# A change to a kernel

A Trainium2 kernel in raw Bass. Each change is traced through the code before it is run; then its result is given, and at the end why.

## The inputs

From the reference program:

~~~python
D_MODEL = 1024
BATCH = 1
SEQ = 512
DEPTH = 2
CHUNK = 64
N_MIXERS = 2
RWKV_HEAD = 64
RWKV_HEADS = D_MODEL // RWKV_HEAD
DECAY_LORA = 64
AAA_LORA = 64
MV_LORA = 32
GATE_LORA = 160
GN_EPS = 64e-5
CONV_WIDTH = 31
FFN_CONV_WIDTH = 3
D_FF = 2816
MEM_TOKENS = 256
XATTN_HEADS = 4
XATTN_HEAD_DIM = D_MODEL // XATTN_HEADS
NORM_EPS = 1e-6
LN_EPS = 1e-5
DEPTH_2 = 1
Q_BLOCK = 128
GLA_HEADS = 4
GLA_DK = 64
GLA_DV = 128
GLA_LOWRANK = 16
GLA_TAU = 16.0
FOX_HEADS = 8
FOX_HD = 64
CONV_W = 3
EPS = 1e-6
GLA_WIDTH = GLA_HEADS * GLA_DV
FOX_WIDTH = FOX_HEADS * FOX_HD
IN_SPLITS = (GLA_HEADS * GLA_DK, GLA_HEADS * GLA_DK, GLA_WIDTH, GLA_WIDTH, GLA_LOWRANK,
             FOX_WIDTH, FOX_WIDTH, FOX_WIDTH, FOX_HEADS, D_MODEL, D_MODEL)
IN_COLS = sum(IN_SPLITS)
IN_OFFSETS = tuple(int(v) for v in np.cumsum(IN_SPLITS)[:-1])
_drawn_inputs = setup_inputs
def setup_inputs(seed=0):
    out = dict(first_inputs(seed))
    for name, value in second_inputs(seed + 1).items():
        if name != "x":
            out[name + "_2"] = value
    return out
def setup_inputs(seed=0):
    import zlib
    import numpy as np
    out = dict(_drawn_inputs(seed))
    spreads = {}
    factors = {'mem_norm_g': 4.211,
     'norm_xattn_g': 6.365,
     'rwkv_w1': 2.908,
     'rwkv_w2': 2.832,
     'rwkv_ln_b': 3.326,
     'conv_b_in': 4.234,
     'conv_ln_b': 4.352,
     'conv_b_out': 2.736,
     'norm_mix_g_2': 3.566,
     'gla_alpha_b_2': 3.462,
     'gla_out_norm_g_2': 8.0,
     'fox_q_norm_g_2': 8.0,
     'fox_k_norm_g_2': 8.0,
     'gate_b_2': 3.801,
     'norm_ffn_g_2': 12.033,
     'conv_b_2': 16.646,
     'norm_final_g_2': 7.821}
    for name, (base, spread) in spreads.items():
        noise = np.random.default_rng([zlib.crc32(name.encode()), seed]).standard_normal(out[name].shape)
        drawn = base * np.exp(spread * noise) if base else spread * noise
        out[name] = __import__('jax').numpy.asarray(drawn.astype(out[name].dtype))
    for name, factor in factors.items():
        out[name] = (out[name] * factor).astype(out[name].dtype)
    return out
~~~

## The kernel

This version passes the check below. Parts that the changes do not touch are left out, as marked.

~~~python
from contextlib import ExitStack
import numpy as np
import concourse.bass as bass
from concourse import mybir
F32 = mybir.dt.float32
F32R = mybir.dt.float32r
ALU = mybir.AluOpType
ACT = mybir.ActivationFunctionType
AX = mybir.AxisListType
P = 128
D = 1024
KT = D // P
T = 512
MEM = 256
FF = 2816
FT = FF // P
BLOCKS = 8
SLOTS = 4
CH = 64
NCH = T // CH
CONVW = 31
HALF = 256
PETAPS = 7
ODD = 2
# ... lines 25 to 60 left out
NPAR = _c
def constants():
    i = np.arange(P)
# ... lines 64 to 70 stand in the diff
            (ss // 16 == tt // 16) & (tt < ss),
            (ss // 32 == tt // 32) & (ss // 16 != tt // 16) & (tt < ss),
            (ss // 32 != tt // 32) & (tt < ss),
            ss < tt, ss <= tt, ss == tt]
    scan = np.broadcast_to(f(np.arange(T) % CH != 0)[None, :], (P, T))
    prep = np.zeros((P, 4, 8), np.float32)
# ... lines 77 to 86 left out
    negsel = np.zeros((P, 8, P), np.float32)
    for h in range(8):
        negsel[32 + h, h, :] = -1
    return {
        "c_common": common,
        "c_prep": prep.reshape(P, -1),
        "c_core": np.concatenate([f(m) for m in core], 1),
# ... lines 94 to 100 stand in the diff
        self.eng, self.sem, self.base, self.n, self.at = eng, sem, 0, 0, None
    def step(self, ins):
        ins.then_inc(self.sem, 1)
        self.n += 1
    def wait(self, back=0):
        v = self.base + self.n - back
        self.eng.wait_ge(self.sem, v if self.at is None else self.at + v)
    def enter(self, i, stride):
        self.base, self.n, self.at = self.base + self.n, 0, i * stride
    def leave(self, rounds, stride):
        assert self.n == stride, (self.n, stride)
        self.base, self.n, self.at = self.base + stride * rounds, 0, None
class Placed:
    def __init__(self, first, count, others):
        self.first, self.count, self.others = first, count, others
    def __getitem__(self, key):
        return (self.first if key[1] < self.count else self.others)[key]
class Plan:
    def __init__(self):
        self.total, self.first = {}, {}
    def take(self, stage, **counts):
        for what, n in counts.items():
            self.first[stage, what] = self.total.get(what, 0)
            self.total[what] = self.first[stage, what] + n
    def norm(self, stage, split=True):
        n = KT if split else 0
        self.take(stage, sq=KT, rstd=1, split=n, val=n)
    def __call__(self, stage, what):
        return self.first[stage, what]
def build_program(nc, dram):
    plan = Plan()
# ... lines 132 to 136 left out
    for stage, n in (("ka", 3), ("lora_w", 1), ("kb", 2), ("lora_a", 1), ("kc", 3), ("gate_in", 2), ("w2a2", 16),
                     ("r", 8), ("v", 8), ("g2", 8), ("o", 8)):
        plan.take(stage, tile=n)
# ... lines 140 to 149 left out
            plan.take("cin", tile=16)
# ... lines 151 to 168 left out
    plan.take("fox_norm", sq=8)
    plan.take("gla", sq=4, split=4)
    plan.take("fox", split=4)
    plan.take("branch", tile=16, full=8, split=KT, val=KT)
    plan.take("out2", tile=8, x=KT)
    plan.norm("norm_ffn2")
    plan.take("norm_ffn2", total=1)
# ... lines 176 to 181 stand in the diff
        def size(shape):
            return 4 * int(np.prod(shape[1:]))
        def at(name, shape, dtype, offset):
            assert offset + size(shape) <= nc.sbuf_usable_end, (name, offset)
            return nc.alloc_sbuf_tensor_at(name, shape, dtype, offset=offset)
        def place(name, shape, dtype=F32):
            t = at(name, shape, dtype, cursor[0])
            cursor[0] += (size(shape) + 31) // 32 * 32
            return t
        def sem(name):
            return ctx.enter_context(nc.semaphore(name))
# ... lines 193 to 195 left out
        xt_at = cursor[0]
        xt = place("xt", [P, KT, T + 1])
        act_at = cursor[0]
        act_odd = place("act_odd", [P, KT, T], F32R)
        cursor[0] += 16384 + 256
        uph, upl = (at("up" + n, [P, KT, T], F32R, act_at + 160 + 16384 * j) for j, n in enumerate("hl"))
# ... lines 202 to 217 stand in the diff
            return xt[:, k, 1:T + 1]
        def pc(name, k=0):
            c = k + PCOL[name]
            return par[:, c:c + 1] if isinstance(c, int) else par[:, bass.ds(c, 1)]
        cursor[0] = zone
        seqs = place("seqs", [P, 5, 16, 4, CH])
# ... lines 224 to 249 left out
        c_core = place("c_core", [P, 7, CH])
# ... lines 251 to 254 left out
        c_post = at("c_post", [P, 5, P], F32, yx_at)
# ... lines 256 to 258 left out
        cursor[0] = zone
# ... lines 260 to 264 left out
        cursor[0] = zone + 32768
# ... lines 266 to 271 left out
        cursor[0] = yx_at + 2048
        meml = place("meml", [P, KT, MEM], F32R)
        meml_end = cursor[0]
        headh = Placed(at("head_odd", [P, KT, T], F32R, meml_end + 352), ODD,
                       at("headh", [P, KT, T], F32R, meml_end + 512))
        headl = at("headl", [P, KT, T], F32R, zone + 32768)
        cursor[0] = zone
# ... lines 279 to 285 stand in the diff
        cursor[0] = zone + 49152
        ub = place("ub", [P, KT, T])
        glu = place("glu", [P, KT, T])
        cursor[0] = meml_end
        gp = place("gp", [P, KT, T + CONVW - 1])
        diag = [place("diag1", [P, PETAPS, P])]
        cursor[0] = zone + 24576
# ... lines 293 to 295 left out
        cursor[0] = zone
# ... lines 297 to 328 left out
        bank = [psum[:, i, :] for i in range(8)]
# ... lines 330 to 346 left out
        omu_ready, h_ready, part_ready = sem("omu_ready"), sem("h_ready"), sem("part_ready")
        sq_ready, sq_used = sem("sq_ready"), sem("sq_used")
# ... lines 349 to 355 stand in the diff
        bsel_in, kss_ready, rn_ready, bsel_mm, kk_ready = (
            sem(n) for n in ("bsel_in", "kss_ready", "rn_ready", "bsel_mm", "kk_ready"))
# ... lines 358 to 386 left out
        SC = 2
        def numbered(names, per=1, first=()):
# ... lines 389 to 463 left out
        def _(pe):
            pe.sem_inc(units_used, UC)
            pe.sem_inc(sq_used, SC)
            pe.sem_inc(bonus_mm, SC)
# ... lines 468 to 482 left out
            def part(stage, k):
                pe.wait_ge(lo_ready, plan(stage, "split") + k + 1 + SC)
            def dense(stage, source, hi, lo, n=T, units=None, skip=0, also=None):
                u0, t0 = UNIT0[stage] + skip, plan(stage, "tile") + skip
                with pe.Fori(0, (units or dict(STREAM)[stage]) // SLOTS) as i:
                    for s in range(SLOTS):
                        split_unit(i * SLOTS + (u0 + s))
                        free_bank(i * SLOTS + (t0 + s))
                        for k in range(KT):
                            if s == 0:
                                part(source, k)
                            mm = product(bank[(t0 + s) % 4][:, 0:n], (u0 + s) % SLOTS, k,
                                         hi[:, k, 0:n], lo[:, k, 0:n], k == 0, k == KT - 1, rest=rest_at(hi, k))
                        mm.then_inc(units_used, 1)
                        if also:
                            also(i, s)
            def apart(t):
                pe.transpose(bank[t % 4][:, 0:P], ident, ident)
            def tile(stage, j, source, hi, lo, n=T, behind_plain=False):
                u, t = UNIT0[stage] + j, plan(stage, "tile") + j
                split_unit(u)
                free_bank(t)
                if behind_plain:
                    apart(t)
                for k in range(KT):
                    part(source, k)
# ... lines 509 to 514 stand in the diff
            def down(stage, source, hi, lo):
                u0, t0 = UNIT0[stage], plan(stage, "tile")
                with pe.Fori(0, 2) as i:
                    for s in range(4):
                        free_bank(i * 4 + (t0 + s))
                        for k in range(FT):
# ... lines 521 to 525 left out
                            mm = product(bank[(t0 + s) % 4][:, :], (u0 + j) % SLOTS, k % BLOCKS,
                                         hi[:, k, :], lo[:, k, :], k == 0, k == FT - 1)
                            if k % BLOCKS == BLOCKS - 1 or k == FT - 1:
                                mm.then_inc(units_used, 1)
            def norm_sum(stage, n=T):
                for k in range(KT):
                    pe.wait_ge(sq_ready, plan(stage, "sq") + k + 1)
# ... lines 533 to 542 stand in the diff
                mixed("ka", j, "k")
            pe.wait_ge(h_ready, KT)
            mixed("lora_w", 0, "w")
# ... lines 546 to 563 left out
            def knorm_sum(j):
                pe.wait_ge(sq_ready, plan("knorm", "sq") + j + 1)
                pe.matmul(psum[0:8, 4 + j // 4, :], selk[:, j % 4, :], key_square(j), start=(j % 4 == 0),
                          stop=(j % 4 == 3)).then_inc(sq_used, 1)
# ... lines 568 to 804 left out
            def variance(k):
# ... lines 806 to 808 left out
                pe.matmul(bank[6 + k % 2], blk64, sq[:, k % 2, :], start=True, stop=True).then_inc(var_pe, 1)
# ... lines 810 to 843 left out
            def values_by_token(l):
                for mt in range(2):
                    for c in range(2):
                        for j in range(4):
                            ins = pe.transpose(bank[4 + 2 * mt + c][:, j * P:(j + 1) * P],
                                               vals[:, 4 * c + j, mt * P:(mt + 1) * P], ident)
# ... lines 850 to 856 stand in the diff
                values_by_token(0)
            def attention(l):
# ... lines 859 to 869 left out
                if l == 0:
# ... lines 871 to 874 left out
                    for j in range(4, 8):
                        tile("q0", j, "norm_x0", acth, actl)
                        if j == 5:
# ... lines 878 to 886 stand in the diff
                    scores(0)
                    for j in range(5, 8):
                        tile("q1", j, "norm_x1", headh, headl)
# ... lines 890 to 915 left out
                tile(f"xo{l}", 0, f"heads{l}", headh, headl, behind_plain=True)
                for j in range(1, KT):
                    tile(f"xo{l}", j, f"heads{l}", headh, headl)
# ... lines 919 to 931 stand in the diff
                def taps(k):
                    pe.wait_ge(diag_ready, k - 1)
# ... lines 934 to 940 left out
                def mean(k0, k1):
                    for k in range(k0, k1):
                        pe.wait_ge(u_ready, max(k + 1, 6))
# ... lines 944 to 951 stand in the diff
                    taps(k)
                    for j in (4 + 2 * k, 5 + 2 * k):
                        tile("cin", j, "norm_conv", acth, actl)
# ... lines 955 to 965 left out
            def hybrid():
# ... lines 967 to 970 left out
                pe.matmul(bank[5][:, :], ones, acc_y[:, :], start=True, stop=True).then_inc(sum_mm, 1)
# ... lines 972 to 1184 left out
        def _(act):
            act.sem_inc(evacuated, UC)
            chain = Chain(act, act_chain)
            def hold():
                act.sem_inc(act_held, 1)
# ... lines 1190 to 1216 left out
            def x_is_ready(stage):
                return lambda k: act.wait_ge(x_ready, k + (plan(stage, "x") + 1 + SC))
# ... lines 1219 to 1225 left out
            def mix_high(name, k0, k1):
                to = mixh[MIX_TO[name]]
                for k in range(k0, k1):
                    m = MIXES.index(name) * KT + k
                    act.wait_ge(val_ready, plan("mixk", "val") + m + 1)
                    act.activation(to[:, k, :], mixed_value(m), ACT.Identity).then_inc(hi_ready, 1)
                    if m + 2 < len(MIXES) * KT:
                        mix_part(m + 2)
            def high_part(stage, to, n=T, count=KT):
                g0, v0 = plan(stage, "split"), plan(stage, "val")
                with act.Fori(0, count // 2) as i:
                    for s in range(2):
                        act.wait_ge(val_ready, i * 2 + (v0 + s + 1))
                        hold()
                        act.activation(to[:, i * 2 + s, 0:n], tmp[:, (g0 + s) % 2, 0:n],
                                       ACT.Identity).then_inc(hi_ready, 1)
# ... lines 1242 to 1256 left out
            def deltas(stage, skip=0, count=8):
                x0 = plan(stage, "x") + skip
                with act.Fori(0, count // 4) as i:
                    for s in range(4):
# ... lines 1261 to 1267 stand in the diff
                def half(i):
                    for s in range(4):
                        for j in range(per - 1):
                            weight_high(UNIT0[stage] + s * per + j + SLOTS, i, 4 * per)
                        act.wait_ge(x_ready, i * 4 + (x0 + s + 1 + SC))
                        act.sem_inc(evacuated, 1)
                        act.wait_ge(val_ready, i * 4 + (v0 + s + 1))
                        hold()
                        act.activation(h[:, i * 4 + s, :], tmp[:, (g0 + s) % 2, :], ACT.Identity).then_inc(hi_ready, 1)
                        for j in range(n):
                            act.wait_ge(sq_used, i * (4 * n) + (sq0 + n * s + j + 1))
# ... lines 1279 to 1289 stand in the diff
                    half(1)
# ... lines 1291 to 1296 stand in the diff
                    for u in range(u0 + 3 * m + SLOTS, u0 + 3 * m + 2 + SLOTS):
                        if u < UNITS:
# ... lines 1299 to 1301 left out
                    act.wait_ge(sq_used, sq0 + m + 1)
# ... lines 1303 to 1305 left out
                for h in range(2):
# ... lines 1307 to 1309 left out
                    act.wait_ge(sq_used, sq0 + KT - 2 + SC)
                    act.activation(sq[:, 1, n], x(KT - 1)[:, n], ACT.Square).then_inc(sq_ready, 1)
                    act.wait_ge(sum_mm, plan("last", "total") + h + 1)
# ... lines 1313 to 1316 left out
            def total_rms(norm, n=T, to=rstd):
                act.wait_ge(sum_mm, plan(norm, "total") + 1)
# ... lines 1319 to 1321 left out
            for k in range(KT):
                act.wait_ge(x_in[k // 2], 16)
                act.wait_ge(sq_used, plan("norm0", "sq") + k + 1)
                act.activation(sq[:, k % 2, :], x(k), ACT.Square).then_inc(sq_ready, 1)
            act.activation(tmp[:, 0, 0:1], b_eps, ACT.Ln)
            act.wait_ge(sum_mm, plan("norm0", "total") + 1)
# ... lines 1328 to 1341 left out
            act.dma_start(selk[:, :, :], dram["c_prep"].rearrange("p (k h) -> p k h", k=4)).then_inc(selk_in, 16)
# ... lines 1343 to 1491 left out
            def post_high(k):
                act.wait_ge(val_ready, v0 + k + 1)
                act.activation(acth[:, k, :], tmp[:, (g0 + k) % 2, :], ACT.Identity).then_inc(hi_ready, 1)
# ... lines 1495 to 1516 left out
            def squares(norm, k, source):
                act.wait_ge(sq_used, plan(norm, "sq") + k + 1)
                act.activation(sq[:, k % 2, 0:source.shape[1]], source, ACT.Square).then_inc(sq_ready, 1)
            def added_o(j):
                act.wait_ge(x_ready, plan("o", "x") + j + 1 + SC)
# ... lines 1522 to 1531 left out
            for k in range(4):
                if k == 1:
                    added_o(3)
                squares("norm_x0", k, x(k))
# ... lines 1536 to 1541 stand in the diff
                    for s in range(4):
                        act.wait_ge(units_used, i * 4 + (u0 + s + 1 + UC))
                        hold()
                        act.activation(to(i * 4 + skip + s), bank_of(t0 + s)[:, 0:n], func).then_inc(evacuated, 1)
# ... lines 1546 to 1553 left out
            def memory_side():
# ... lines 1555 to 1563 left out
                for j in range(4, 16):
                    kv_tile(j)
                    if j < 12:
                        act.wait_ge(val_ready, v0 + j - 3)
                        act.activation(acth[:, j - 4, :], stream_value(j - 4), ACT.Identity).then_inc(hi_ready, 1)
                    if j == 4:
                        act.wait_ge(lo_ready, plan("norm_mem0", "split") + KT + SC)
# ... lines 1571 to 1573 left out
            def attention(l):
                def exps(h):
                    act.wait_ge(smax_ready, 4 * l + h + 1)
                    for tt in range(4):
                        ins = act.activation(prob[:, h % 2, tt, :],
                                             bank[4 + tt // 2][:, (tt % 2) * MEM:(tt % 2 + 1) * MEM], ACT.Exp,
                                             bias=snegm[:, h, tt:tt + 1], scale=1.0 / 16,
# ... lines 1581 to 1594 left out
                for h in range(4):
# ... lines 1596 to 1599 left out
                    for j in range(2 * h, 2 * h + 2):
                        t = plan(f"heads{l}", "tile") + j
                        act.wait_ge(tile_full, plan(f"heads{l}", "full") + j + 1)
                        act.wait_ge(lo_ready, g0 + j + 1)
# ... lines 1604 to 1610 stand in the diff
                g0, v0 = plan(up, "split"), plan(up, "val")
                per = 2 if l < 2 else 1
                with act.Fori(0, FT // 2) as i:
                    for s in range(4):
                        weight_high(UNIT0[up] + s + SLOTS, i)
                    for s in range(2):
                        act.wait_ge(conv_ready, i * (2 * per) + (c0 + per * s + 1 + UC))
                        act.activation(sg[:, s, :], cg[:, s, :],
                                       ACT.Silu if l < 2 else ACT.Gelu_apprx_tanh).then_inc(gate_ready, 1)
                    for s in range(2):
                        act.wait_ge(val_ready, i * 2 + (v0 + s + 1))
                        hold()
                        act.activation(hidh[:, i * 2 + s, :], tmp[:, (g0 + s) % 2, :],
                                       ACT.Identity).then_inc(hi_ready, 1)
# ... lines 1625 to 1630 left out
            def convolution():
                act.wait_ge(x_ready, plan("down0", "x") + KT + SC)
# ... lines 1633 to 1636 left out
                def sigmoid(k):
                    act.wait_ge(evacuated, plan("cin", "tile") + 2 * k + 2 + UC)
                    act.activation(glu[:, k, :], glu[:, k, :], ACT.Sigmoid,
                                   bias=pc("conv_b_in", k + KT)).then_inc(sig_ready, 1)
# ... lines 1641 to 1650 left out
                def convolved(k):
                    act.wait_ge(tap_ready, k + 1)
                    act.activation(ub[:, k, :], bank[4 + k % 4], ACT.Identity, bias=pc("conv_dw_b", k)).then_inc(u_ready, 1)
# ... lines 1654 to 1718 left out
            def hybrid():
# ... lines 1720 to 1823 left out
                def fox_exps(h):
# ... lines 1825 to 1827 left out
                    for qt in range(4):
# ... lines 1829 to 1832 left out
                        ins = act.activation(fp[:, h % 2, FOX_OFF[qt]:FOX_OFF[qt] + n], bank[b][:, o:o + n], ACT.Exp,
                                             bias=fneg[:, h, qt:qt + 1], accum_out=fsum[:, h, qt:qt + 1])
# ... lines 1835 to 1838 left out
                for h in range(4):
                    act.activation(acth[:, h, :], gr[:, h, :], ACT.Identity).then_inc(hi_ready, 1)
                fox_exps(1)
                g0 = plan("fox", "split")
                for h in range(8):
# ... lines 1844 to 1855 left out
                    act.wait_ge(lo_ready, g0 + p + 1)
                    act.activation(tmp[r, (g0 + p) % 2, :], bank[3 + 4 * (h % 2)][r, :],
                                   ACT.Identity).then_inc(fo_a, 1)
                    if h % 2:
                        act.wait_ge(fo_a, h + 1)
                        act.activation(acth[:, 4 + p, :], tmp[:, (g0 + p) % 2, :], ACT.Identity).then_inc(hi_ready, 1)
                g0, v0 = plan("branch", "split"), plan("branch", "val")
                for k in range(KT):
                    act.wait_ge(val_ready, v0 + k + 1)
                    act.activation(yh[:, k, :], tmp[:, (g0 + k) % 2, :], ACT.Identity).then_inc(hi_ready, 1)
# ... lines 1866 to 1872 stand in the diff
                    act.dma_start(dram["out"][:, k:k + 2, HALF:T], xt[:, k:k + 2, HALF + 1:T + 1]).then_inc(out_in, 16)
                act.wait_ge(out_in, 16 * KT)
# ... lines 1875 to 1882 left out
            last_norm()
        @block.vector
# ... lines 1885 to 1890 stand in the diff
            mul, add, sub = ALU.mult, ALU.add, ALU.subtract
            def bank_of(t):
                return bank[t % 4]
            def lows(stage, h, l, i, n=T):
                g = plan(stage, "split")
                for s in range(2):
                    dve.wait_ge(hi_ready, i * 2 + (g + s + 1))
                    dve.tensor_tensor(l[:, i * 2 + s, 0:n], tmp[:, (g + s) % 2, 0:n],
                                      h[:, i * 2 + s, 0:n].bitcast(F32), sub).then_inc(lo_ready, 1)
            def normed(stage, source, gain, h=None, l=None, n=T):
                dve.wait_ge(rstd_ready, plan(stage, "rstd") + 1)
                with dve.Fori(0, KT // 2) as i:
                    for s in range(2):
                        dve.wait_ge(lo_ready, i * 2 + (plan(stage, "split") + s + 1))
                        dve.scalar_tensor_tensor(
                            out=tmp[:, (plan(stage, "split") + s) % 2, 0:n], in0=source(i * 2 + s),
                            scalar=gain(i * 2 + s), in1=rstd[:, 0:n], op0=mul, op1=mul).then_inc(val_ready, 1)
                    lows(stage, h or acth, l or actl, i, n)
            def added(stage, per, skip, i, s, bias=None):
                xk = xt[:, i * 4 + (skip + s), 1:T + 1]
                dve.wait_ge(units_used, i * (4 * per) + (UNIT0[stage] + (skip + s + 1) * per + UC))
                b = bank_of(plan(stage, "tile") + skip + s)
                if bias:
                    ins = dve.scalar_tensor_tensor(out=xk, in0=b, scalar=pc(bias, i * 4 + s), in1=xk, op0=add, op1=add)
                else:
                    ins = dve.tensor_tensor(xk, xk, b, add)
                ins.then_inc(x_ready, 1)
            def residual(stage, skip=0, count=KT):
# ... lines 1919 to 1925 stand in the diff
                chain.wait()
                def half(i):
                    for s in range(4):
                        k = i * 4 + s
                        xk, t_ = xt[:, k, 1:T + 1], tmp[:, (g0 + s) % 2, :]
                        added(stage, per, 0, i, s, bias)
                        dve.wait_ge(x_ready, i * 4 + (x0 + s + 1 + SC))
                        dve.wait_ge(lo_ready, i * 4 + (g0 + s + 1))
                        dve.tensor_scalar(t_, xk, pc(gain[0], k + col), pc(gain[1], k) if n == 2 else None,
                                          mul, mul if n == 2 else ALU.bypass).then_inc(val_ready, 1)
                        dve.wait_ge(hi_ready, i * 4 + (g0 + s + 1))
                        dve.tensor_tensor(l[:, k, :], t_, h[:, k, :].bitcast(F32), sub).then_inc(lo_ready, 1)
                        for j, b in enumerate(acc):
# ... lines 1939 to 1953 stand in the diff
                chain.wait()
                for m in range(KT - 1):
                    added("down2", 3, m, 0, 0)
                    dve.wait_ge(sq_ready, sq0 + m + 1)
                    dve.wait_ge(sq_used, sq0 + m + SC)
                    dve.tensor_tensor(rstd[:, :], rstd[:, :], sq[:, m % 2, :], add).then_inc(sq_used, 1)
                for h in range(2):
# ... lines 1961 to 1963 left out
                    dve.tensor_tensor(xk, xk, bank_of(t0 + KT - 1 + h)[:, 0:HALF], add).then_inc(x_ready, 1)
# ... lines 1965 to 1974 left out
            for k in range(KT):
                dve.wait_ge(sq_ready, plan("norm0", "sq") + k + 1)
                dve.wait_ge(sq_used, plan("norm0", "sq") + k + SC)
                dve.tensor_tensor(rstd[:, :], rstd[:, :], sq[:, k % 2, :], add).then_inc(sq_used, 1)
# ... lines 1979 to 1986 left out
            def mix_value(m):
                name, k = MIXES[m // KT], m % KT
                dve.wait_ge(part_ready, m + 1)
                dve.wait_ge(lo_ready, plan("mixk", "split") + m + 1)
                dve.scalar_tensor_tensor(out=mixed_value(m), in0=xt[:, k, 0:T], scalar=pc("mu", k + MU[name] * KT),
                                         in1=mixed_part(m), op0=mul, op1=add).then_inc(val_ready, 1)
            def mix_low(m):
                to, k = MIX_TO[MIXES[m // KT]], m % KT
                dve.wait_ge(hi_ready, plan("mixk", "split") + m + 1)
                dve.tensor_tensor(mixl[to][:, k, :], mixed_value(m), mixh[to][:, k, :].bitcast(F32),
                                  sub).then_inc(lo_ready, 1)
# ... lines 1998 to 2177 left out
            def post_value(n):
# ... lines 2179 to 2189 left out
                dve.wait_ge(lo_ready, g0 + n + 1)
# ... lines 2191 to 2193 left out
            def post_low(k):
                dve.wait_ge(hi_ready, g0 + k + 1)
                dve.sem_inc(evacuated, 1)
                dve.tensor_tensor(actl[:, k, :], tmp[:, (g0 + k) % 2, :], acth[:, k, :].bitcast(F32), sub).then_inc(lo_ready, 1)
# ... lines 2198 to 2205 left out
            def squares_added(norm, k, n=T):
                dve.wait_ge(sq_ready, plan(norm, "sq") + k + 1)
                dve.wait_ge(sq_used, plan(norm, "sq") + k + SC)
                dve.tensor_tensor(rstd[:, 0:n], rstd[:, 0:n], sq[:, k % 2, 0:n], add).then_inc(sq_used, 1)
# ... lines 2210 to 2219 left out
            chain.wait()
            for k in range(4):
                squares_added("norm_x0", k)
# ... lines 2223 to 2228 stand in the diff
                    def stream_low(k):
                        dve.wait_ge(hi_ready, s0 + k + 1)
                        dve.tensor_tensor(actl[:, k, :], stream_value(k), acth[:, k, :].bitcast(F32), sub).then_inc(lo_ready, 1)
                    dve.wait_ge(rstd_ready, plan("norm_x0", "rstd") + 1)
                    for k in range(KT):
                        dve.wait_ge(lo_ready, s0 + k + 1)
# ... lines 2235 to 2239 left out
                else:
                    dve.wait_ge(rstd_ready, plan("norm_x1", "rstd") + 1)
                def queries(j0, j1):
                    for j in range(j0, j1):
                        dve.wait_ge(units_used, UNIT0["q1"] + j + 1 + UC)
                        dve.tensor_tensor(query[:, j, :], bank_of(plan("q1", "tile") + j), rstd[:, :],
                                          mul).then_inc(evacuated, 1)
# ... lines 2247 to 2252 left out
                def head_lows(h):
                    for j in range(2 * h, 2 * h + 2):
                        dve.wait_ge(hi_ready, g0 + j + 1)
                        dve.tensor_tensor(headl[:, j, :], tmp[:, (g0 + j) % 2, :], headh[:, j, :].bitcast(F32),
                                          sub).then_inc(lo_ready, 1)
# ... lines 2258 to 2276 left out
                for h in range(4):
# ... lines 2278 to 2281 left out
                    if h < 2:
                        soft_max(h + 2)
# ... lines 2284 to 2290 stand in the diff
                t0, u0, c0 = plan(f"up{l}", "tile"), UNIT0[f"up{l}"], plan(f"up{l}", "conv")
                g0, v0 = plan(f"up{l}", "split"), plan(f"up{l}", "val")
                dve.wait_ge(rstd_ready, plan(f"norm_ffn{l}", "rstd") + 1)
# ... lines 2294 to 2303 left out
                with dve.Fori(0, FT // 2) as i:
                    chain.enter(i, 8)
                    for s in range(4):
                        col = (i * 2 + s // 2) * 3 + ((s % 2) * FT * 3 + l * 2 * FT * 3)
# ... lines 2308 to 2311 left out
                    for s in range(4):
                        col = (i * 2 + s // 2) * 3 + ((s % 2) * FT * 3 + l * 2 * FT * 3)
# ... lines 2314 to 2317 left out
                    for s in range(4):
                        col = (i * 2 + s // 2) * 3 + ((s % 2) * FT * 3 + l * 2 * FT * 3)
# ... lines 2320 to 2323 left out
                    for s in range(2):
                        dve.wait_ge(gate_ready, i * 2 + (c0 // 2 + s + 1))
                        dve.wait_ge(conv_ready, i * 4 + (c0 + 2 * s + 2 + UC))
                        dve.wait_ge(lo_ready, i * 2 + (g0 + s + 1))
# ... lines 2328 to 2330 left out
                if l == 1:
                    residual_normed("down1", 3, "norm_h", ["final_norm_g", "norm_mix_g_2"], [acc_x, acc_y])
                    dve.wait_ge(sq_used, plan("norm_h", "sq") + 2 * KT + SC)
# ... lines 2334 to 2337 left out
            def convolution():
                chain.step(dve.memset(gp[:, :, 0:CONVW - 1], 0.0))
                chain.wait()
                t0 = plan("cin", "tile")
# ... lines 2342 to 2357 left out
                def tap(k, j, back):
                    acc = bank[4 + k % 4]
# ... lines 2360 to 2454 left out
            def hybrid():
# ... lines 2456 to 2544 left out
                def fox_max(h):
                    for q0, q1 in ((0, 3), (3, 4)):
# ... lines 2547 to 2552 left out
                        dve.tensor_scalar(fneg[:, h, q0:q1], fmax[:, h, q0:q1], -1.0, None, mul).then_inc(fmax_ready, 1)
                def fox_lows(p):
                    dve.wait_ge(hi_ready, g0 + p + 1)
                    dve.tensor_tensor(actl[:, 4 + p, :], tmp[:, (g0 + p) % 2, :], acth[:, 4 + p, :].bitcast(F32),
                                      sub).then_inc(lo_ready, 1)
# ... lines 2558 to 2569 left out
                for h in range(4):
                    dve.wait_ge(hi_ready, plan("gla", "split") + h + 1)
                    dve.wait_ge(gla_done, h + 1)
                    dve.tensor_tensor(actl[:, h, :], gr[:, h, :], acth[:, h, :].bitcast(F32), sub).then_inc(lo_ready, 1)
# ... lines 2574 to 2587 left out
                with dve.Fori(0, KT // 2) as i:
                    for s in range(2):
# ... lines 2590 to 2593 left out
                        dve.wait_ge(units_used, i * 2 + (u0 + s + 1 + UC))
                        dve.tensor_tensor(gb, gb, bank_of(t0 + 2 * s + 1), mul).then_inc(evacuated, 1)
                        dve.wait_ge(evacuated, i * 4 + (t0 + 2 * s + 2 + UC))
# ... lines 2597 to 2603 stand in the diff
                    chain.enter(i, 4)
                    for s in range(2):
                        j = i * 2 + s
# ... lines 2607 to 2621 left out
                    for s in range(2):
                        dve.wait_ge(evacuated, i * 4 + (t0 + 2 * s + 2 + UC))
                        dve.wait_ge(gate_ready, i * 2 + (2 * FT + s + 1))
                        dve.wait_ge(lo_ready, i * 2 + (g0 + s + 1))
# ... lines 2626 to 2728 left out
~~~

## The check

Each version is built for the chip and then run in the instruction-level simulator with its race detector on. The run must end, and the outputs must be finite and agree with the reference within bounds. A version can fail by a data race, a semaphore race, a deadlock, NaN or inf, wrong values, a read of memory that it has not written, or a refusal by the build. The simulator fills memory that was never written with NaN and refuses most reads of bytes that still belong to an earlier tile.

## Change 1, to the kernel above

~~~diff
--- before.py
+++ after.py
@@ -64,7 +64,7 @@
     s, t = i[:, None], i[None, :]
     same64 = (s // 64) == (t // 64)
     f = lambda m: m.astype(np.float32)
-    common = np.concatenate([f(s == t), np.ones((P, P), np.float32), f(same64)], 1)
+    common = np.concatenate([f(s == t), f(same64)], 1)
     tt = np.arange(64)[None, :]
     ss = s % 64
     core = [(ss // 16 == tt // 16) & (ss < tt),
@@ -94,7 +94,7 @@
         "c_post": np.concatenate([bsel.reshape(P, -1), centre], 1),
         "c_hybrid": np.concatenate([scan, gla, fox, negsel.reshape(P, -1)], 1),
     }
-CONST_COLS = {"c_common": 3 * P, "c_prep": 4 * 8, "c_core": 7 * CH, "c_post": 5 * P,
+CONST_COLS = {"c_common": 2 * P, "c_prep": 4 * 8, "c_core": 7 * CH, "c_post": 5 * P,
               "c_hybrid": T + 2 * P + 8 * P}
 class Chain:
     def __init__(self, eng, sem):
@@ -176,6 +176,8 @@
     plan.take("up2", tile=2 * FT, split=FT, val=FT, conv=FT)
     plan.take("down2", tile=8, x=KT)
     plan.take("last", sq=KT + 1, rstd=2, total=2)
+    for stage in ("norm_x0", "norm_ffn0", "norm_conv", "norm_x1", "norm_ffn1", "norm_ffn2"):
+        plan.take(stage, sums=1)
     ctx = ExitStack()
     with ctx:
         cursor = [2048]
@@ -202,16 +204,19 @@
         acth, actl = Placed(act_odd, ODD, uph), upl
         par = place("par", [P, NPAR + 6])
         eps = par[:, NPAR:NPAR + 6]
-        common = place("common", [P, 3 * P])
+        common = place("common", [P, 2 * P])
+        ones_r = place("ones", [P, P], F32R)
         omu = at("omu", [P, 7 * KT], F32, 229120)
         tmp_at = cursor[0]
         tmp = place("tmp", [P, 2, T])
         sq_at = cursor[0]
         sq = place("sq", [P, 2, T])
+        sums = at("sums", [P, 2, T], F32R, sq_at)
         rstd_at = cursor[0]
         rstd = place("rstd", [P, T])
         zone = cursor[0]
-        ident, ones, blk64 = (common[:, j * P:(j + 1) * P] for j in range(3))
+        ident, blk64 = (common[:, j * P:(j + 1) * P] for j in range(2))
+        ones = ones_r[:, :].bitcast(F32)
         b_eps, b_ln, b_gn, b_rn, b_q, b_eps2 = (eps[:, j:j + 1] for j in range(6))
         MU = {"r": 0, "w": 1, "k": 2, "v": 3, "a": 4, "g": 5}
         def x(k):
@@ -279,7 +284,6 @@
         hidh, hidl = place("hidh", [P, FT, T], F32R), place("hidl", [P, FT, T], F32R)
         cu_at = cursor[0]
         cu = place("cu", [P, 4, T + 2])
-        firsth, firstl = (at("first" + n, [P, KT, T], F32R, zone + 49504 + 16384 * j) for j, n in enumerate("hl"))
         assert act_at % 512 == 32 and zone % 512 == 192
         cg, cv, sg = (place("ffn_" + n, [P, 2, T]) for n in ("cg", "cv", "sg"))
         acc_y, acc_x = (at("acc_" + n, [P, T], F32, cu_at + 8256 + 2048 * j) for j, n in enumerate("yx"))
@@ -349,7 +353,7 @@
         rstd_ready = sem("rstd_ready")
         val_ready, hi_ready, lo_ready = sem("val_ready"), sem("hi_ready"), sem("lo_ready")
         mid_split = sem("mid_split")
-        first_hi, first_lo = sem("first_hi"), sem("first_lo")
+        sum_hi, sum_lo, ones_ready = sem("sum_hi"), sem("sum_lo"), sem("ones_ready")
         x_ready = sem("x_ready")
         sum_mm, acc_ready = sem("sum_mm"), sem("acc_ready")
         dve_chain, act_chain = sem("dve_chain"), sem("act_chain")
@@ -509,6 +513,13 @@
                     ins = product(bank[t % 4][:, 0:n], u % SLOTS, k, hi[:, k, 0:n], lo[:, k, 0:n],
                                   k == 0, k == KT - 1, rest=rest_at(hi, k))
                 ins.then_inc(units_used, 1)
+            def split_total(stage):
+                pe.wait_ge(sum_lo, plan(stage, "sums") + 1)
+                for j in range(2):
+                    for c in range(0, T, HALF):
+                        ins = pe.matmul(bank[4][:, c:c + HALF], ones_r[:, :], sums[:, j, c:c + HALF],
+                                        start=j == 0 and c == 0, stop=j == 1 and c + HALF == T)
+                ins.then_inc(sum_mm, 1)
             def norm_total(stage, n=T):
                 pe.wait_ge(sq_used, plan(stage, "sq") + KT + SC)
                 pe.matmul(bank[4][:, 0:n], ones, rstd[:, 0:n], start=True, stop=True).then_inc(sum_mm, 1)
@@ -533,10 +544,11 @@
                     pe.matmul(bank[4][:, 0:n], ones, sq[:, k % 2, 0:n], start=(k == 0),
                               stop=(k == KT - 1)).then_inc(sq_used, 1)
             pe.wait_ge(common_in, 16)
+            pe.wait_ge(ones_ready, 1)
             norm_total("norm0")
             for b in (1, 2):
-                pe.matmul(bank[b][:, 0:3 * P], ones, common[:, :], start=True, stop=True)
-                pe.matmul(bank[b][:, 3 * P:T], ones, ident, start=True, stop=True)
+                pe.matmul(bank[b][:, 0:2 * P], ones, common[:, :], start=True, stop=True)
+                pe.matmul(bank[b][:, 2 * P:T], ones, common[:, :], start=True, stop=True)
             def mixed(stage, j, name):
                 tile(stage, j, "mix" + name, mixh[MIX_TO[name]], mixl[MIX_TO[name]])
             for j in range(3):
@@ -850,7 +862,7 @@
                         ins.then_inc(vt_mm, 1)
             def memory_side():
                 dense("kv0", "norm_mem0", memh, meml, n=MEM, units=4)
-                norm_total("norm_x0")
+                split_total("norm_x0")
                 dense("kv0", "norm_mem0", memh, meml, n=MEM, units=12, skip=4)
                 pe.wait_ge(lo_ready, plan("norm_x0", "split") + KT + SC)
                 pe.wait_ge(evacuated, plan("kv0", "tile") + 16 + UC)
@@ -878,9 +890,9 @@
                             second_scores()
                 else:
                     tile("q1", 0, "norm_x1", headh, headl)
+                    tile("q1", 1, "norm_x1", headh, headl)
                     pe.wait_ge(vt_ready, 8)
-                    norm_total("norm_x1")
-                    tile("q1", 1, "norm_x1", headh, headl, behind_plain=True)
+                    split_total("norm_x1")
                     for j in range(2, 5):
                         tile("q1", j, "norm_x1", headh, headl)
                     pe.wait_ge(evacuated, plan("q1", "tile") + 2 + UC)
@@ -919,13 +931,11 @@
             def ffn(l):
                 up, norm = f"up{l}", f"norm_ffn{l}"
                 tile(up, 0, norm, uph, upl)
-                norm_total(norm)
-                pe.wait_ge(first_hi, KT * (l + 1))
-                pe.wait_ge(first_lo, KT * (l + 1))
-                tile(up, 1, norm, firsth, firstl, behind_plain=True)
-                tile(up, 2, norm, firsth, firstl)
-                dense(up, norm, uph, upl, units=2 * FT - 4, skip=3)
-                tile(up, 2 * FT - 1, norm, uph, upl)
+                tile(up, 1, norm, uph, upl)
+                split_total(norm)
+                dense(up, norm, uph, upl, units=2 * FT - 4, skip=2)
+                for j in range(2 * FT - 2, 2 * FT):
+                    tile(up, j, norm, uph, upl)
                 if l < 2:
                     down(f"down{l}", up, hidh, hidl)
             def convolution():
@@ -944,8 +954,8 @@
                         ins = pe.matmul(bank[5][:, :], ones, ub[:, k, :], start=(k == 0), stop=(k == KT - 1))
                     return ins
                 tile("cin", 0, "norm_conv", acth, actl)
-                norm_total("norm_conv")
-                tile("cin", 1, "norm_conv", acth, actl, behind_plain=True)
+                tile("cin", 1, "norm_conv", acth, actl)
+                split_total("norm_conv")
                 for j in range(2, 8):
                     tile("cin", j, "norm_conv", acth, actl)
                 for k in range(2, 6):
@@ -1261,7 +1271,10 @@
                         act.wait_ge(x_ready, i * 4 + (x0 + s + 1 + SC))
                         act.sem_inc(evacuated, 1)
                         weight_high(UNIT0[stage] + skip + s + SLOTS, i)
-            def deltas_normed(stage, per, norm, gain=None, h=acth, again=None):
+            def sum_high(stage):
+                act.wait_ge(sq_used, plan(stage, "sq") + KT + SC)
+                act.activation(sums[:, 0, :], rstd[:, :], ACT.Identity).then_inc(sum_hi, 1)
+            def deltas_normed(stage, per, norm, gain=None, h=acth):
                 x0, sq0 = plan(stage, "x"), plan(norm, "sq")
                 g0, v0 = plan(norm, "split"), plan(norm, "val")
                 n = 2 if gain else 1
@@ -1279,11 +1292,6 @@
                             hold()
                             act.activation(sq[:, (n * s + j) % 2, :], x(i * 4 + s), ACT.Square,
                                            scale=pc(gain, i * 4 + s) if j else 1.0).then_inc(sq_ready, 1)
-                        if again:
-                            act.wait_ge(hi_ready, i * 4 + (g0 + s + 1))
-                            hold()
-                            act.activation(again[:, i * 4 + s, :], h[:, i * 4 + s, :].bitcast(F32),
-                                           ACT.Identity).then_inc(first_hi, 1)
                         weight_high(UNIT0[stage] + (s + 1) * per - 1 + SLOTS, i, 4 * per)
                 if isinstance(h, Placed):
                     half(0)
@@ -1291,6 +1299,8 @@
                 else:
                     with act.Fori(0, 2) as i:
                         half(i)
+                if not gain:
+                    sum_high(norm)
             def last_deltas():
                 u0, x0, sq0 = UNIT0["down2"], plan("down2", "x") + SC, plan("last", "sq")
                 for m in range(KT - 1):
@@ -1536,6 +1546,7 @@
             for k in range(4, KT):
                 added_o(k)
                 squares("norm_x0", k, x(k))
+            sum_high("norm_x0")
             def evac(stage, to, func=ACT.Identity, n=T, count=None, skip=0, bias=None):
                 u0, t0 = UNIT0[stage] + skip, plan(stage, "tile") + skip
                 with act.Fori(0, (count or dict(STREAM)[stage]) // 4) as i:
@@ -1604,7 +1615,7 @@
                         act.activation(tmp[:, (g0 + j) % 2, :], bank_of(t), ACT.Identity).then_inc(evacuated, 1)
                         act.wait_ge(evacuated, t + 1 + UC)
                         act.activation(headh[:, j, :], tmp[:, (g0 + j) % 2, :], ACT.Identity).then_inc(hi_ready, 1)
-                deltas_normed(f"xo{l}", 1, f"norm_ffn{l}", h=uph, again=firsth)
+                deltas_normed(f"xo{l}", 1, f"norm_ffn{l}", h=uph)
             def ffn(l):
                 total_rms(f"norm_ffn{l}")
                 up, c0 = f"up{l}", plan(f"up{l}", "conv")
@@ -1866,7 +1877,7 @@
                     weight_high(UNIT0["branch"] + k + SLOTS)
                     if k < 5:
                         sigmoids(2 * k + 6, 2 * k + 8)
-                deltas_normed("out2", 1, "norm_ffn2", h=uph, again=firsth)
+                deltas_normed("out2", 1, "norm_ffn2", h=uph)
             def last_norm():
                 for k in (0, 4):
                     act.wait_ge(x_ready, plan("down2", "x") + SC + 2 * KT + 1 + k + 2)
@@ -1885,6 +1896,7 @@
         def _(dve):
             dve.sem_inc(x_ready, SC)
             dve.sem_inc(lo_ready, SC)
+            dve.memset(ones_r[:, :].bitcast(F32), 1.0).then_inc(ones_ready, 1)
             dve.sem_inc(prep_done, 1)
             dve.sem_inc(conv_ready, UC)
             chain = Chain(dve, dve_chain)
@@ -1919,7 +1931,10 @@
                 with dve.Fori(0, count // 4) as i:
                     for s in range(4):
                         added(stage, 1, skip, i, s)
-            def residual_normed(stage, per, norm, gain, acc, col=0, h=acth, l=actl, bias=None, again=None):
+            def sum_low(stage):
+                dve.wait_ge(sum_hi, plan(stage, "sums") + 1)
+                dve.tensor_tensor(sums[:, 1, :], rstd[:, :], sums[:, 0, :].bitcast(F32), sub).then_inc(sum_lo, 1)
+            def residual_normed(stage, per, norm, gain, acc, col=0, h=acth, l=actl, bias=None):
                 x0, sq0, g0, n = plan(stage, "x"), plan(norm, "sq"), plan(norm, "split"), len(acc)
                 for b in acc:
                     chain.step(dve.memset(b[:, :], 0.0))
@@ -1939,15 +1954,14 @@
                             dve.wait_ge(sq_ready, i * (4 * n) + (sq0 + n * s + j + 1))
                             dve.wait_ge(sq_used, i * (4 * n) + (sq0 + n * (s - 1) + j + 1 + SC))
                             dve.tensor_tensor(b[:, :], b[:, :], sq[:, (n * s + j) % 2, :], add).then_inc(sq_used, 1)
-                        if again:
-                            dve.wait_ge(lo_ready, i * 4 + (g0 + s + 1 + SC))
-                            dve.tensor_copy(again[:, k, :], l[:, k, :].bitcast(F32)).then_inc(first_lo, 1)
                 if isinstance(h, Placed):
                     half(0)
                     half(1)
                 else:
                     with dve.Fori(0, 2) as i:
                         half(i)
+                if n == 1:
+                    sum_low(norm)
             def residual_last():
                 x0, sq0, t0 = plan("down2", "x"), plan("last", "sq"), plan("down2", "tile")
                 chain.step(dve.memset(rstd[:, :], 0.0))
@@ -2223,6 +2237,7 @@
             for k in range(4, KT):
                 added("o", 1, k, 0, 0)
                 squares_added("norm_x0", k)
+            sum_low("norm_x0")
             def attention(l):
                 if l == 0:
                     s0 = plan("norm_x0", "split")
@@ -2284,7 +2299,7 @@
                     if h:
                         head_lows(h - 1)
                 head_lows(3)
-                residual_normed(f"xo{l}", 1, f"norm_ffn{l}", ["norm_ffn_g"], [rstd], l * KT, uph, upl, again=firstl)
+                residual_normed(f"xo{l}", 1, f"norm_ffn{l}", ["norm_ffn_g"], [rstd], l * KT, uph, upl)
             def ffn(l):
                 dve.memset(cu[:, :, 0:2], 0.0).then_inc(pad_ready, 1)
                 dve.wait_ge(pad_ready, l + 1)
@@ -2597,7 +2612,7 @@
                         dve.wait_ge(lo_ready, i * 2 + (g0 + s + 1))
                         dve.tensor_tensor(tmp[:, (g0 + s) % 2, :], ga, gb, add).then_inc(val_ready, 1)
                     lows("branch", yh, yl, i)
-                residual_normed("out2", 1, "norm_ffn2", ["norm_ffn_g_2"], [rstd], 0, uph, upl, again=firstl)
+                residual_normed("out2", 1, "norm_ffn2", ["norm_ffn_g_2"], [rstd], 0, uph, upl)
             def ffn2(scaled):
                 t0, v0, g0 = plan("up2", "tile"), plan("up2", "val"), plan("up2", "split")
                 with dve.Fori(0, FT // 2) as i:
~~~

### Trace

1. Hunks in order.
- `common` loses the ones block; `CONST_COLS["c_common"]` goes from 3P to 2P.
- `plan.take(stage, sums=1)` for norm_x0, norm_ffn0, norm_conv, norm_x1, norm_ffn1, norm_ffn2: indices 0 to 5.
- `common` is [P, 2P]; new `ones_r` [P, P] F32R; new `sums` [P, 2, T] F32R placed at `sq_at`; `ones` is an F32 bitcast of `ones_r`.
- `firsth`, `firstl`, `first_hi`, `first_lo` go; `sum_hi`, `sum_lo`, `ones_ready` come.
- PE: new `split_total` (four matmuls into bank 4); a wait on `ones_ready`; changed matmuls into banks 1 and 2; `split_total` replaces `norm_total` at six stages; tile order changes in q1, up and cin.
- ACT: `sum_high` writes `sums[:, 0]`; `again` copies go.
- DVE: memset of `ones_r`; `sum_low` writes `sums[:, 1]`; `again` copies go.

2. Space. `common` shrinks from 1536 to 1024 bytes and `ones_r` takes 512, so `tmp_at`, `sq_at`, `rstd_at` and `zone` do not move. `assert ... zone % 512 == 192` still holds. `sums` is 4096 bytes, exactly the size of `sq`, and does not reach `rstd`.

3. Do the `sums` indices follow execution order? The calls are `sum_high("norm_x0")`, then `deltas_normed` for xo0 (norm_ffn0), the norm after down0 (norm_conv), norm_x1, xo1 (norm_ffn1), out2 (norm_ffn2). norm_h has two accumulators (`[acc_x, acc_y]`), so `n == 1` skips it on DVE, and `if not gain` skips it on ACT. Its ACT call is left out, but the square counts with `n = 2 if gain else 1` have to match DVE's two accumulators. Each semaphore gets six increments, waited at 1 to 6 in order. Each `split_total` gives one `sum_mm` increment, as `norm_total` did.

4. Ordering of the `sums` writes against `sq`, for norm_x0 with sq0 = plan("norm_x0", "sq"). `sq_used` starts at SC = 2, and each add increments it on completion. `sum_high` waits for `sq_used >= sq0 + 8 + 2`, the eighth add, so `rstd` is complete and all reads of both `sq` slots are done. Those adds each waited on `sq_ready`, so ACT's squares are complete too. `sum_low` waits on `sum_hi`, then reads `rstd` and `sums[:, 0]` and writes `sums[:, 1]`. PE waits on `sum_lo`. The chain of add, high, low and matmul is closed by semaphores.

5. Who next overwrites `rstd` and the `sums` bytes? `total_rms` starts with `act.wait_ge(sum_mm, ...)`, which follows PE's last matmul, which follows `sum_low`; the write of `rstd` is therefore ordered. Later `sq` writes are ACT squares, issued after that same `sum_mm` wait in `ffn`, which opens with `total_rms`. The rest of `total_rms` and the other uses of `sq` are left out.

6. Can the later total deadlock? In `ffn`, PE runs tiles 0 and 1 before `split_total`. Each needs `free_bank` of tile t−4 or nearer, that is of xo tiles (of out2 tiles in `ffn(2)`), released by `act.sem_inc(evacuated, 1)` inside `half`, and weight units made by `weight_high` in `half`. ACT finishes `half`, runs `sum_high` and only then waits on `sum_mm`. DVE runs `sum_low` straight after `half`. No wait of tile 1 depends on `rstd_ready`, given a lookahead of SLOTS = 4 units. Unit count: 2 + (44 − 4 = 40 with skip 2, units 2 to 41) + tiles 42 and 43 = 44, and 40 / 4 = 10 trips. In q1, `vt_ready` now follows tile 1, and the wait `evacuated >= q1 + 2` still follows the total. No cycle shows.

7. Accumulation in `split_total`. Matmul (j=0, c=0) has `start`: it clears the bits of all of bank 4 and writes columns 0 to 255. (0, 256) finds clear bits and overwrites columns 256 to 511. (1, 0) and (1, 256) add. The Trainium skill page "PSUM — Partial Sum Buffer" gives this idiom: first flag only on the first matmul in the bank, with disjoint columns. The page "TensorE: Matmul & The Clock Gate" states that matmuls complete in program order, so the increment on the last one covers all four. The sum is ones · (hi + lo), the full total.

8. The matmuls into banks 1 and 2 write columns 0:256 and 256:512 from `common` [P, 256]. The shapes match, and both run after `common_in` and `ones_ready`. The second `start` clears bits, not data.

9. The removed `behind_plain=True` dropped the `apart` transposes. These followed a plain fp32 matmul before a float32r product. `split_total` is float32r on both operands, so tile 1 no longer follows a plain one. The waits that went with the `again` blocks were `hi_ready`, `lo_ready`, `first_hi` and `first_lo`. They guarded only the copies. Tile 1 reads `uph` and `upl` after `part(source, k)`, and `dense` waits through `part` at s == 0.

10. Legality of the new float32r operands. On the printed lines, the other float32r matmul operands are written with a float32r output: `acth` by `act.activation`, `actl` by `dve.tensor_tensor(actl[...], ...)`, and the removed copy had output `again[:, k, :]` as F32R. On the printed lines, `.bitcast(F32)` of them appears only on reads. `sums` follows this pattern in both `sum_high` and `sum_low`. `ones_r` does not. Its only writer is `dve.memset(ones_r[:, :].bitcast(F32), 1.0)`, a float32 write, and `split_total` then uses `ones_r[:, :]` as a float32r stationary operand. Is a float32r operand produced by a plain float32 write allowed? The Trainium skill page "DMA: Bandwidth & Descriptors" treats a float32r destination as a cast, so float32r is a conversion made at the write. Whether the build checks the producer of a float32r matmul operand, the Trainium skill does not say. Numerically 1.0 is exact, so only a refusal is at stake. The tensor is declared F32R, and the line writes through a bitcast on purpose, which suggests memset takes no float32r output.

11. The alias of `sums` and `sq`. `sums[:, 0]` and `sums[:, 1]` are each written under their own name before PE reads them. After that, `sq` is rewritten by squares before `squares_added` or the adds in `half` read it. Uses such as `variance` read `sq` after writes that are left out; `variance` belongs before norm_x0. In convolution and hybrid, readers of `sq` are not printed.

12. The memset on DVE. Its neighbours are `sem_inc` calls, and it has no inputs. PE is the only printed reader of `ones`, behind `pe.wait_ge(ones_ready, 1)`, which stands before its first matmul.

13. Weighing. Counts, orders, bank flags and space all close on printed lines. The open point is step 10, a possible refusal of the memset-written float32r operand, which no printed line shows to be certain. The riskiest new access is ACT's write of `sums[:, 0]` over `sq`, closed by `act.wait_ge(sq_used, plan(stage, "sq") + KT + SC)`. The forecast is a pass, with a build refusal as the likeliest alternative.

Verdict before the run: it passes the check (chance of passing: 66 in 100).

### Result

The version passed the check. It also gave the right result on a Trainium2 chip.

## Why change 1 passed

A near version read memory that it had not written, or went out of bounds:

~~~text
RuntimeError: Attempt to read data for sbuf tensor ones_r_58 (id: 15) accessed memory that's potentially conflicting with
  - common_57 (line 188, 
~~~

From that version to this one (the hunks that bear on the fault; one other is left out):

~~~diff
--- before.py
+++ after.py
@@ -65,5 +65,5 @@
     same64 = (s // 64) == (t // 64)
     f = lambda m: m.astype(np.float32)
-    common = np.concatenate([f(s == t), np.ones((P, P), np.float32), f(same64)], 1)
+    common = np.concatenate([f(s == t), f(same64)], 1)
     tt = np.arange(64)[None, :]
     ss = s % 64
@@ -205,7 +205,6 @@
         par = place("par", [P, NPAR + 6])
         eps = par[:, NPAR:NPAR + 6]
-        common_at = cursor[0]
-        common = place("common", [P, 3 * P])
-        ones_r = at("ones_r", [P, P], F32R, common_at + 4 * P)
+        common = place("common", [P, 2 * P])
+        ones_r = place("ones", [P, P], F32R)
         omu = at("omu", [P, 7 * KT], F32, 229120)
         tmp_at = cursor[0]
@@ -217,5 +216,6 @@
         rstd = place("rstd", [P, T])
         zone = cursor[0]
-        ident, ones, blk64 = (common[:, j * P:(j + 1) * P] for j in range(3))
+        ident, blk64 = (common[:, j * P:(j + 1) * P] for j in range(2))
+        ones = ones_r[:, :].bitcast(F32)
         b_eps, b_ln, b_gn, b_rn, b_q, b_eps2 = (eps[:, j:j + 1] for j in range(6))
         MU = {"r": 0, "w": 1, "k": 2, "v": 3, "a": 4, "g": 5}
@@ -354,5 +354,5 @@
         val_ready, hi_ready, lo_ready = sem("val_ready"), sem("hi_ready"), sem("lo_ready")
         mid_split = sem("mid_split")
-        sum_hi, sum_lo = sem("sum_hi"), sem("sum_lo")
+        sum_hi, sum_lo, ones_ready = sem("sum_hi"), sem("sum_lo"), sem("ones_ready")
         x_ready = sem("x_ready")
         sum_mm, acc_ready = sem("sum_mm"), sem("acc_ready")
@@ -545,8 +545,9 @@
                               stop=(k == KT - 1)).then_inc(sq_used, 1)
             pe.wait_ge(common_in, 16)
+            pe.wait_ge(ones_ready, 1)
             norm_total("norm0")
             for b in (1, 2):
-                pe.matmul(bank[b][:, 0:3 * P], ones, common[:, :], start=True, stop=True)
-                pe.matmul(bank[b][:, 3 * P:T], ones, ident, start=True, stop=True)
+                pe.matmul(bank[b][:, 0:2 * P], ones, common[:, :], start=True, stop=True)
+                pe.matmul(bank[b][:, 2 * P:T], ones, common[:, :], start=True, stop=True)
             def mixed(stage, j, name):
                 tile(stage, j, "mix" + name, mixh[MIX_TO[name]], mixl[MIX_TO[name]])
@@ -1896,4 +1897,5 @@
             dve.sem_inc(x_ready, SC)
             dve.sem_inc(lo_ready, SC)
+            dve.memset(ones_r[:, :].bitcast(F32), 1.0).then_inc(ones_ready, 1)
             dve.sem_inc(prep_done, 1)
             dve.sem_inc(conv_ready, UC)
~~~

The weak point was the new float32r name for the ones matrix. The rule comes from the check and the message: the simulator refuses most reads under one tensor's name of bytes that still belong to another tensor.

The near version declared `ones_r = at("ones_r", [P, P], F32R, common_at + 4 * P)`. That is bytes 512 to 1023 of `common`, the ones block, and nothing wrote them as `ones_r`. The message names `ones_r_58` against `common_57`. The reader is likely the first matmul of `split_total("norm_x0")`, which takes `ones_r[:, :]`; the message does not name the instruction.

The passing version gives the matrix its own 512 bytes with `place("ones", [P, P], F32R)` and shrinks `common` from 1536 to 1024 bytes, so `zone` stays put. `dve.memset(ones_r[:, :].bitcast(F32), 1.0).then_inc(ones_ready, 1)` writes it under its own name. `pe.wait_ge(ones_ready, 1)` stands before `norm_total("norm0")`.

The other alias, `sums` over `sq`, holds because `sum_high` and `sum_low` write both halves as `sums` before `pe.wait_ge(sum_lo, ...)` lets PE read them.

The near version's bytes held ones from `c_common`, so harm on a chip is unlikely (not run).

The trace in hindsight. Steps 10 to 12 decided it: each new name has its own writer, and `ones_ready` orders the memset before PE's reads. At least two statements do not hold. Step 13 says that counts and orders all close on printed lines, but several steps rested on left-out lines, as listed below. Step 9 gives the wrong reason for tile 1: the diff moves tile 1 ahead of the total, so it now follows tile 0, and the float32r operands of `split_total` bear on tile 2, which follows it.

The result settles step 10 for this memset: the build accepted the float32r operand that the memset wrote through the float32 bitcast, and the chip result was right. It also settles the unprinted `sq` readers of step 11 for this check.

Several steps rested on left-out lines: step 3 (the ACT call for norm_h, the call order of norm_conv and norm_x1), step 5 (the rest of `total_rms`), step 6 (`free_bank`, `weight_high`) and step 11 (`variance`). Step 9 guessed the purpose of `apart` and took `product` as float32r without its body.

To carry over. When a change adds a tensor of another dtype over existing SBUF bytes, find the instruction that writes those bytes under the new name, and the wait that orders it before the first read. A constant loaded under the old name does not count for the simulator.
